# A change to a kernel

A Trainium2 kernel in raw Bass. Each change is traced through the code before it is run; then its result is given, and at the end why.

## The inputs

From the reference program:

~~~python
D_MODEL = 1024
BATCH = 1
SEQ = 256
DEPTH = 4
N_MIXERS = 3
EPS = 1e-6
SB_HEAD_DIM = 64
SB_HEADS = D_MODEL // SB_HEAD_DIM
Q_BLOCK = 128
CHUNK = 128
SG_WIDTH = D_MODEL
SG_GROUPS = 8
SG_HEAD_DIM = SG_WIDTH // SG_GROUPS
SSM_GROUP = 16
SSM_GROUPS = D_MODEL // SSM_GROUP
SSM_STATE = 64
DT_MIN = 1e-3
DT_MAX = 1e-1
D_FF = 2816
CONV_K = 3
N_A = (DEPTH + 2) // 3
N_B = (DEPTH + 1) // 3
N_C = DEPTH // 3
DEPTH_2 = 1
HEAD_DIM = 64
ROPE_DIM = HEAD_DIM // 4
ROPE_THETA = 500000.0
NORM_EPS = 1e-6
ATTN_SCALE = HEAD_DIM ** -0.5
NSA_HEADS = 8
NSA_GROUPS = 2
NSA_REP = NSA_HEADS // NSA_GROUPS
CMP_LEN = 32
CMP_STRIDE = 16
CMP_HIDDEN = 256
SEL_BLOCK = 64
SEL_TOPN = 8
WINDOW = 512
WIN_QBLOCK = 128
NSA_QCHUNK = 64
MOBA_HEADS = 8
MOBA_BLOCK = 256
MOBA_TOPK = 3
MOBA_QCHUNK = 16
PAD_MULT = 256
D_FF_2 = ((-(-8 * D_MODEL // 3)) + 255) // 256 * 256
PLE_DIM = 256
IN_COLS = sum(IN_SPLITS)
IN_CUTS = tuple(int(c) for c in np.cumsum(IN_SPLITS)[:-1])
def setup_inputs(seed=0):
    out = dict(first_inputs(seed))
    for name, value in second_inputs(seed + 1).items():
        if name != "x":
            out[name + "_2"] = value
    return out
def setup_inputs(seed=0):
    import zlib
    import numpy as np
    out = dict(_drawn_inputs(seed))
    spreads = {}
    factors = {'sg_norm_g': 2.926,
     'ssm_lam_re': 8.0,
     'ssm_log_dt': 2.749,
     'ssm_b_re': 3.601,
     'ssm_b_im': 3.583,
     'ssm_c_re': 3.63,
     'ssm_c_im': 3.501,
     'ffn_conv_b': 4.392,
     'nsa_q_gain_2': 6.33,
     'nsa_kc_gain_2': 8.0,
     'nsa_ks_gain_2': 8.0,
     'nsa_kw_gain_2': 8.0,
     'nsa_pe_k_2': 8.0,
     'nsa_pe_v_2': 3.957,
     'moba_q_gain_2': 6.347,
     'moba_k_gain_2': 7.138,
     'g_ple_2': 3.645}
    for name, (base, spread) in spreads.items():
        noise = np.random.default_rng([zlib.crc32(name.encode()), seed]).standard_normal(out[name].shape)
        drawn = base * np.exp(spread * noise) if base else spread * noise
        out[name] = __import__('jax').numpy.asarray(drawn.astype(out[name].dtype))
    for name, factor in factors.items():
        out[name] = (out[name] * factor).astype(out[name].dtype)
    return out
~~~

## The kernel

This version passes the check below. Parts that the changes do not touch are left out, as marked.

~~~python
from contextlib import ExitStack
import numpy as np
import concourse.bass as bass
from concourse import mybir
ALU = mybir.AluOpType
ACT_F = mybir.ActivationFunctionType
AX = mybir.AxisListType
F32 = mybir.dt.float32
F32R = mybir.dt.float32r
I32 = mybir.dt.int32
P = 128
T = 256
# ... lines 13 to 19 left out
NHL = 3
MAGIC = 12582912.0
SCALE = 64 ** -0.5
SEMAPHORE = {name: of for of, names in {
    "s5_prep_dve": ("s5_int", "s5_scale", "s5_par", "s5_kd", "s5_rden"),
    "s5_prep_pool": ("s5_exponent", "s5_angle", "s5_den", "s5_rows", "s5_param", "s5_iota", "s5_table", "s5_mult", "s5_bmul", "s5_bp",
                     "s5_emul", "s5_e0", "s5_e", "s5_d", "s5_zero"),
    "trig_act": ("s5_sin", "s5_abs", "s5_cos", "nsa_sin", "nsa_abs", "nsa_cos"),
    "nsa_prep_dve": ("nsa_turn", "nsa_pos", "nsa_angle", "pos_zero", "nsa_rot"),
    "const_pool": ("const", "nsa_const", "fg2", "ws_masked"),
# ... lines 30 to 36 stand in the diff
    "cmp_pe": ("dup_out", "ht_turned", "c_kv", "c_tab", "c_scores", "c_turned", "c_out"),
    "cmp_dve": ("kt2", "fl_in", "fl_cut", "hid", "kc_raw", "vc", "c_step", "kc_mean", "rope_kc", "kc", "bd", "sc_top", "c_prob", "cmp_out"),
    "cmp_act": ("fh_cut", "ht", "kc_sq", "sc_exp", "c_pc"),
    "heads_dve": ("head_out", "head_ss", "turn_mean", "vv_n", "qt_dve", "mix_out"),
    "heads_act": ("kcv", "head_sq", "qt_act", "vv_m", "mix_sig"),
    "merge_dve": ("gate_mul", "gate_sum"),
    "soft_dve": ("a_max", "a_nmax", "a_recip", "a_scale"),
    "stick_dve": ("zm", "zl", "m_sum"),
    "stick_act": ("z_exp", "ln1p", "w_exp"),
    "resid_dve": ("x_half", "x_new"),
# ... lines 47 to 59 left out
    def up(self, name, *key, by=1):
        of = SEMAPHORE.get(name, name)
        n = self.count.get(of, 0) + by
        self.count[of] = n
        assert self.value.get((name, key), n if self.final else None) == (n if self.final else None), (name, key)
        self.value[name, key] = n
        return self.handle.get(of), by
    def on(self, name, *key):
        return SEMAPHORE.get(name, name), self.value[name, key] if self.final else 0
# ... lines 69 to 71 left out
    def then_inc(self, sem, by):
        return self
# ... lines 74 to 77 left out
    def wait_ge(self, name, value):
        if self.e is not None and self.seen.get(name, 0) < value:
            self.seen[name] = value
            self.e.wait_ge(self.sig.handle[name], value)
# ... lines 82 to 113 left out
def carve(ar, off, *dims):
    n = int(np.prod(dims))
    v = ar[:, off:off + n]
    if len(dims) == 2:
        v = v.rearrange("p (a b) -> p a b", b=dims[1])
    elif len(dims) == 3:
        v = v.rearrange("p (a b c) -> p a b c", b=dims[1], c=dims[2])
    elif len(dims) == 4:
        v = v.rearrange("p (a b c d) -> p a b c d", b=dims[1], c=dims[2], d=dims[3])
    return v
def rows(w, r0, n, c0, c1):
    return w[r0:r0 + n * P, c0:c1].rearrange("(k p) n -> p k n", p=P)
def weight_plan(A):
# ... lines 127 to 141 left out
        up, dn = (A["ffn_w_up"][l], A["ffn_w_down"][l]) if l < 4 else (A["w_ffn_in_2"][0], A["w_ffn_out_2"][0])
# ... lines 143 to 145 left out
                    tile(("up", l, s, blk), rows(up, 0, 8, s * DFF + blk * 256, s * DFF + (blk + 1) * 256), 8, 256)
# ... lines 147 to 162 left out
    def second():
        win = A["w_in_2"][0]
        tile(("kc",), rows(win, 0, 8, 512, 768), 8, 256)
        for name, c0 in (("qm", 1304), ("km", 1816), ("vm", 2328), ("qn", 0), ("kvn", 768)):
# ... lines 167 to 186 left out
class Net:
    def __init__(self, nc, A, out, stack):
        self.nc, self.A, self.out = nc, A, out
        self.sig = Signals()
        self.up, self.on = self.sig.up, self.sig.on
# ... lines 192 to 201 left out
        self.ar = sb("arena", [P, 10240])
        self.ar2 = sb("arena2", [P, 9216])
# ... lines 204 to 218 left out
        self.jk = carve(self.ar, 8192, 2, D)
        self.cst = carve(self.ar2, 8192, 7, P)
        self.wsS = carve(self.ar2, 7168, 8, P)
        self.wsT = carve(self.ar2, 6144, 8, P)
# ... lines 223 to 242 left out
    def cut_hi(self, ac, key, ahead=NHL - 1):
# ... lines 244 to 334 left out
    def add_residual(self, dv, st, nxt, key):
# ... lines 336 to 350 left out
        self.rstd(dv, nxt, 1)
    def rstd(self, dv, st, t):
# ... lines 353 to 368 left out
        po.affine_select(out=self.ident[:, :], in_=self.ident[:, :], compare_op=ALU.not_equal, fill=1.0, base=0,
                         pattern=[[-1, P]], channel_multiplier=1).then_inc(*self.up("const", "ident"))
        po.memset(self.nones[:, :], -1.0).then_inc(*self.up("const", "nones"))
        po.wait_ge(*self.on("const", "nones"))
        po.affine_select(out=self.ntri[:, :], in_=self.nones[:, :], compare_op=ALU.is_ge, fill=0.0, base=0,
                         pattern=[[-1, P]], channel_multiplier=1).then_inc(*self.up("const", "ntri"))
        po.memset(self.hpi[:, :], float(np.pi / 2)).then_inc(*self.up("const", "hpi"))
        po.memset(self.mhalf[:, :], -0.5).then_inc(*self.up("const", "mhalf"))
    def setup_sp(self, sp):
# ... lines 378 to 382 left out
        pst = self.ar[:, 0:P]
        sp.dma_start(pst[0:64, :], self.A["norm_g"].rearrange("a b (k p) -> (a b k) p", p=P)).then_inc(*self.up("gains_in", by=16))
    def gains_pe(self, pe):
        pe.wait_ge(*self.on("gains_in"))
        pe.wait_ge(*self.on("const", "ident"))
        pe.transpose(self.B[0][:, 0:64], self.ar[0:64, 0:P], self.ident[0:64, 0:64]).then_inc(*self.up("gains_turned"))
# ... lines 389 to 403 left out
    def diag(self, st):
        return carve(self.ar, 2048, 2, P) if st == "second" else carve(self.ar, 8192, 2, P)
    def wait_x(self, e, st, t, j, half=False):
        if st == "stick0":
            e.wait_ge(*self.on(f"x_in{t}{j}"))
        elif half:
# ... lines 410 to 412 left out
    def norm_act(self, ac, st, gcol, more=None):
# ... lines 414 to 452 left out
    def diag_dve(self, dv, st, t):
        rs, dg = self.small("rs" + st, 6), self.diag(st)
        dv.wait_ge(*self.on("rstd", st, t))
# ... lines 456 to 458 left out
    def rstd_pool(self, po, st):
        rs = self.small("rs" + st, 6)
        for t in range(2):
# ... lines 462 to 464 left out
            po.tensor_tensor(rs[:, t:t + 1], rs[:, 2 + t:3 + t], self.mhalf[:, 0:1], ALU.pow).then_inc(*self.up("rstd", st, t))
# ... lines 466 to 491 left out
    def conv_buf(self, blk):
        return carve(self.ar, (blk % 2) * 1024, 4, 256)
    def gate_buf(self, blk):
        return carve(self.ar, 2048 + (blk % 2) * 512, 2, 256)
    def prod_buf(self, blk):
        return carve(self.ar, 3072 + (blk % 2) * 512, 2, 256)
# ... lines 498 to 504 left out
                    w = self.tile(pe, "up", l, s, blk)
# ... lines 506 to 522 left out
    def ffn_act(self, ac, l, hook=None):
# ... lines 524 to 597 left out
    def stick_bufs(self):
        m, w, ln = ([self.ar[:, o + 384 * i:o + 384 * i + 384] for i in range(n)] for o, n in ((6144, 4), (7680, 4), (9216, 2)))
        return carve(self.ar, 0, 8, 256), carve(self.ar, 2048, 8, 256), carve(self.ar, 4096, 2, D), (m, ln, w)
# ... lines 601 to 606 left out
    def stick_pe(self, pe, st, early=None):
# ... lines 608 to 649 left out
        def values(p):
# ... lines 651 to 657 left out
            elif 1 <= p < 5:
# ... lines 659 to 691 left out
    def stick_act(self, ac, st, early=None):
# ... lines 693 to 702 left out
        def fill(what, *key):
            if what == "proj":
                self.cut_hi(ac, ("proj", st, key[0]))
            elif what == "qk":
# ... lines 707 to 786 left out
    def stick_pool(self, po, st, early=None):
# ... lines 788 to 862 left out
    def gating_bufs(self):
        return (carve(self.ar, 0, 8, 256), carve(self.ar, 2048, 2, D), carve(self.ar, 4096, 8, P), carve(self.ar, 5120, 2, D),
                [self.ar[:, 7168 + i * 256:7424 + i * 256] for i in range(3)])
# ... lines 866 to 931 left out
    def gating_pool(self, po):
        ss, rs = self.small("ssg", 2), self.small("rsg", 2)
        po.wait_ge(*self.on("vg_mean"))
        po.tensor_tensor(rs, ss, self.mhalf[:, 0:2], ALU.pow).then_inc(*self.up("vg_rstd"))
    def gating_dve(self, dv, nxt):
# ... lines 937 to 961 left out
        for s in range(4):
            self.cut_lo(dv, ("gu", s))
            if s == 0:
                dv.wait_ge(*self.on("vg_rstd"))
# ... lines 966 to 974 left out
    def s5_views(self):
        v = [carve(self.ar2, 4608 + 32 * i, 32) for i in range(12)]
# ... lines 977 to 984 left out
        k["row"] = [self.ar2[0:32, 4096 + P * i:4096 + P * i + P] for i in range(4)]
        return k
    def s5_prep_bufs(self):
        a, a2 = self.ar, self.ar2
        return {"br": carve(a2, 5120, 32, 16), "bi": carve(a2, 5632, 32, 16), "Bp": a2[:, 0:4096].rearrange("p (q c i h) -> p q c i h", q=32, c=2, i=4),
                "bm": [carve(a2, 7168 + 512 * i, 32, 16) for i in range(4)], "T": carve(a, 4096, 32, 2, 64),
                "tm": [carve(a2, 2048 * i, 32, 64) for i in range(2)],
                "c": [carve(a, 4096 + 1024 * i, 8, 2, 64) for i in range(2)], "E0": [carve(a, 6144 + 1024 * i, 32, 32) for i in range(2)],
                "e0": [carve(a, 8192 + 512 * i, 32, 16) for i in range(2)], "em": [carve(t, 0, 32, 16) for t in (self.em, self.p2)],
                "TT": a[:, 4096:6144].rearrange("p (j q i n) -> p j q i n", j=4, q=4, i=4), "KP": carve(a2, 8192, 8, 4, 32), "DE": carve(a2, 8192, 8, 32),
                "KT": a[:, 9216:10240].rearrange("p (j d n) -> p j d n", j=8, d=4),
                "BM": [a[:, 6144 + 1024 * i:7168 + 1024 * i] for i in range(2)]}
    def s5_in(self):
        return self.ar2[:, 0:4096].rearrange("p (j q c s) -> p j q c s", j=8, q=4, c=2)
    def s5_out(self):
        return self.ar2[:, 4096:8192].rearrange("p (c q d h) -> p c q d h", c=2, q=32, d=4)
# ... lines 1001 to 1003 left out
    def s5_params_pool(self, po):
# ... lines 1005 to 1059 left out
        sq, p2 = carve(self.ar2, 4992, 2, 32), k["p2"]
# ... lines 1061 to 1079 left out
        po.dma_start(self.s5w.rearrange("j p n -> p j n")[:, :, 0:512],
                     self.ar[:, 4096:8192].rearrange("p (j n) -> p j n", j=8)).then_inc(*self.up("s5w_tab", by=16))
# ... lines 1082 to 1105 left out
    def s5_powers_pool(self, po):
# ... lines 1107 to 1119 left out
        po.memset(self.ar[:, 4096:6144], 0.0).then_inc(*self.up("s5_zero"))
# ... lines 1121 to 1177 left out
    def s5_prep_act(self, ac, l):
# ... lines 1179 to 1187 left out
        def at1(blk):
            if blk + 1 in self.S5_B:
# ... lines 1190 to 1193 left out
                for hf in range(2):
                    j = 2 * (blk - self.S5_K - 1) + hf
                    ac.wait_ge(*(self.on("s5_turned", 1, blk, hf) if blk in self.S5_B else self.on("s5_turned", 1, self.S5_K, 0)))
                    for g in range(2):
                        ins = ac.activation(b["BM"][hf].rearrange("p (a g h) -> p a g h", a=32, g=2)[:, :, g, :],
                                            self.ar2[:, 512 * j:512 * j + 512].rearrange("p (a h) -> p a h", h=16), ACT_F.Copy, scale=par6[:, g:g + 1])
# ... lines 1200 to 1217 left out
    def s5_prep_dve(self, dv, l):
# ... lines 1219 to 1226 left out
        def at0(blk):
            if blk == 1:
                dv.wait_ge(*self.on("s5_turned", 0, 1, 0))
                dv.tensor_copy(self.ar2[:, 4608:4704], self.B[0][:, 0:96]).then_inc(*self.up("prep_out", 0, 1))
# ... lines 1231 to 1251 left out
        def at1(blk):
# ... lines 1253 to 1255 left out
            if blk in self.S5_B:
                for hf in range(2):
                    j = 2 * (blk - self.S5_B[0]) + hf
                    dv.wait_ge(*self.on("s5_turned", 1, blk, hf))
                    ins = dv.tensor_copy(self.ar2[:, 512 * j:512 * j + 512], banks[hf][:, :])
# ... lines 1261 to 1280 left out
            if blk == self.S5_KP:
                dv.wait_ge(*self.on("s5_turned", 1, blk, 0))
                for hf in range(2):
                    ins = dv.tensor_copy(b["KP"][:, 4 * hf:4 * hf + 4, :, :].rearrange("p j q n -> p (j q n)"), banks[hf][:, :])
                ins.then_inc(*self.up("prep_out", 1, blk))
        return at0 if l == 0 else at1
    def s5_bufs(self):
        a = self.ar
        r = {"t": [carve(a, 6144 + 512 * i, 4, 2, 64) for i in range(2)], "z": [carve(a, 7168 + 512 * i, 4, 2, 64) for i in range(2)],
             "cz": [carve(a, 8192 + 512 * i, 4, 2, 64) for i in range(2)], "sz": [carve(a, 9216 + 512 * i, 4, 2, 64) for i in range(2)],
# ... lines 1291 to 1301 stand in the diff
    def glu_bank(self, hf, c, t):
        return self.B[4 - 4 * hf + 2 * t + c]
    def s5_pe(self, pe):
        U4, _, R = self.s5_bufs()
        B = self.B
        def u_slot(s):
            w = self.tile(pe, "su", s)
            if s >= 2:
                pe.wait_ge(*self.on("u_act", s - 2))
                pe.wait_ge(*self.on("u_dve", s - 2))
            if s == 0:
                ins = self.feat_major_pair(pe, w, B[4], "s5")
            else:
                for m in range(2):
                    ins = self.feat_major(pe, w, m, 8, B[4 + s % 2][:, m * 256:(m + 1) * 256], self.xh, self.xl)
            ins.then_inc(*self.up("tile", "su", s))
        def drive(j):
            pe.wait_ge(*self.on("u_masked", j))
            pe.wait_ge(*self.on("prep_out", 1, self.S5_B[-1]))
            if j >= 2:
                pe.wait_ge(*self.on("bu", j - 2))
            for qq in range(4):
                for c in range(2):
                    for g in range(2):
                        o = B[j % 2][64 * g:64 * g + 64, (2 * qq + c) * 64:(2 * qq + c + 1) * 64]
                        ins = pe.matmul(o, self.s5_in()[:, j, qq, c, :], R["um"][j % 2][:, g, qq, :], start=True, stop=True)
            ins.then_inc(*self.up("drive", j))
        def read_out(j):
            toep, xc = self.s5_toep(j), self.s5_xc(j)
            cz, sz = R["cz"][j % 2], R["sz"][j % 2]
            def y(qq, i):
# ... lines 1333 to 1341 left out
            pe.wait_ge(*self.on("cz", j))
            pe.wait_ge(*self.on("sz_im", j))
            for c in range(2):
                for src in (cz, sz):
# ... lines 1346 to 1369 left out
        drive(0)
        drive(1)
        u_slot(2)
        drive(2)
        u_slot(3)
        drive(3)
        for j in range(8):
            read_out(j)
            if j < 4:
                drive(j + 4)
            if j in (4, 6):
                glu(0, (j - 4) // 2, 0)
        glu(1, 0, 0)
        glu(1, 1, 0)
        for hf in range(2):
            glu(hf, 1, 1)
            glu(hf, 0, 1)
# ... lines 1387 to 1394 stand in the diff
    def s5_load_toep(self, ac, j):
        for jj in range(4):
            ac.wait_ge(*self.on(f"s5w_t{jj}", 1))
        if j >= 2:
            ac.wait_ge(*self.on("y", j - 2))
        ac.dma_start(self.s5_toep(j).rearrange("p q i n -> p (q i n)"), self.s5w[j, :, 512:1024]).then_inc(*self.up(f"toep_in{j % 2}", j, by=16))
    def s5_expand(self, ac, j):
        _, par6, _ = self.s5_masks()
        ac.wait_ge(*self.on("s5_e", 3, 1))
        if j >= 2:
            ac.wait_ge(*self.on("y", j - 2))
        for c in range(2):
            for g in range(2):
                ins = ac.activation(self.s5_xc(j)[c][:, :, g, :], self.s5_out()[:, c, 4 * j:4 * j + 4, :, :].rearrange("p q d h -> p (q d) h"),
                                    ACT_F.Copy, scale=par6[:, g:g + 1])
        ins.then_inc(*self.up("s5_xc", j))
# ... lines 1411 to 1417 stand in the diff
    def s5_masked(self, ac, j):
        U4, _, R = self.s5_bufs()
        par, _, _ = self.s5_masks()
        ac.wait_ge(*self.on("u_act", j // 2))
        ac.wait_ge(*self.on("u_dve", j // 2))
        ac.wait_ge(*self.on("drive", j - 2))
        for g in range(2):
            ins = ac.activation(R["um"][j % 2][:, g, :, :], U4[:, j, :, :], ACT_F.Copy, scale=par[:, g:g + 1])
        ins.then_inc(*self.up("u_masked", j))
    def s5_unfold(self, e, s, own):
        U4, _, _ = self.s5_bufs()
        e.wait_ge(*self.on("tile", "su", s))
        for qq in own:
            for i in range(4):
                src = self.B[4 + s % 2][32 * qq:32 * qq + 32, :].rearrange("p (m c i) -> p m c i", m=2, i=4)[:, :, :, i]
                dst = U4[32 * i:32 * i + 32, 2 * s:2 * s + 2, qq, :]
                ins = e.activation(dst, src, ACT_F.Copy) if own[0] == 0 else e.tensor_copy(dst, src)
        ins.then_inc(*self.up("u_act" if own[0] == 0 else "u_dve", s))
    def s5_act(self, ac):
        _, yT, R = self.s5_bufs()
        B = self.B
        def gelu(n):
# ... lines 1440 to 1445 left out
        for j in range(3):
            self.s5_load_tab(ac, j)
# ... lines 1448 to 1451 left out
        self.cut_hi(ac, ("su", 1))
        self.s5_expand(ac, 0)
        self.s5_unfold(ac, 1, (0, 1))
        self.s5_magnitudes(ac, 0)
        self.s5_magnitudes(ac, 1)
        self.cut_hi(ac, ("su", 2))
        self.s5_expand(ac, 1)
        self.s5_unfold(ac, 2, (0, 1, 2))
        self.s5_load_tab(ac, 3)
        self.cut_hi(ac, ("su", 3))
# ... lines 1462 to 1467 stand in the diff
            if j == 3:
# ... lines 1469 to 1478 stand in the diff
                self.s5_masked(ac, j + 6)
            if j % 2 and j != 3:
                gelu(j // 2)
            if j == 4:
                self.cut_hi(ac, ("glu", 0, 0, 0))
            if j == 6:
                self.cut_hi(ac, ("glu", 0, 1, 0))
        self.cut_hi(ac, ("glu", 1, 0, 0))
        self.cut_hi(ac, ("glu", 1, 1, 0))
        for hf in range(2):
            self.cut_hi(ac, ("glu", hf, 1, 1))
            self.cut_hi(ac, ("glu", hf, 0, 1))
            for t in range(2):
                g = self.ar[:, 4096 + 512 * (2 * hf + t):4608 + 512 * (2 * hf + t)]
                ac.wait_ge(*(self.on("tile", "glu", hf, 1, 1) if t else self.on("glu_first", hf, 1, 1)))
                ac.activation(g, self.glu_bank(hf, 1, t)[:, :], ACT_F.Sigmoid).then_inc(*self.up("glu_gate", hf, t))
    def s5_pool(self, po):
        U4, _, R = self.s5_bufs()
        par, _, _ = self.s5_masks()
        for j in range(4):
            po.wait_ge(*self.on("u_act", j // 2))
            po.wait_ge(*self.on("u_dve", j // 2))
            if j >= 2:
                po.wait_ge(*self.on("drive", j - 2))
            po.tensor_tensor(R["um"][j % 2].rearrange("p g q c -> p g (q c)"),
                             U4[:, j, :, :].rearrange("p q c -> p (q c)").unsqueeze(1).to_broadcast([P, 2, 256]),
                             par.unsqueeze(2).to_broadcast([P, 2, 256]), ALU.mult).then_inc(*self.up("u_masked", j))
        for h in range(8):
            po.wait_ge(*(self.on("z_in", h + 1) if h < 7 else self.on("cz", 7)))
            po.wait_ge(*self.on("scan", h))
            if h >= 2:
                po.wait_ge(*self.on("y", h - 2))
            po.tensor_tensor(R["sz"][h % 2][:, :, 1, :], R["z"][h % 2][:, :, 0, :], self.s5_tab(h)[:, :, 1, :],
                             ALU.mult).then_inc(*self.up("sz_im", h))
    def s5_dve(self, dv, nxt):
        U4, yT, R = self.s5_bufs()
        mag4, B = self.s5_views()["mag4"], self.B
        def turn_in(n):
# ... lines 1517 to 1520 left out
            dv.wait_ge(*self.on("drive", n))
# ... lines 1522 to 1526 left out
        def turned(n):
            z, (t1, t2) = R["z"][n % 2], R["t"]
            dv.wait_ge(*self.on("bu", n))
            if n >= 2:
                dv.wait_ge(*self.on("cz", n - 2))
                dv.wait_ge(*self.on("sz_im", n - 2))
            dv.tensor_tensor(z[:, :, 0, :], t1[:, :, 0, :], t2[:, :, 1, :], ALU.add)
            dv.tensor_tensor(z[:, :, 1, :], t1[:, :, 1, :], t2[:, :, 0, :], ALU.subtract).then_inc(*self.up("z_in", n))
        def scan(n):
# ... lines 1536 to 1538 left out
            dv.tensor_tensor_scan(z, self.s5_mag(n).rearrange("p q c t -> p (q c t)"), z, 0.0, ALU.mult, ALU.add).then_inc(*self.up("scan", n))
        def turn_out(n):
            dv.wait_ge(*self.on("scan", n))
# ... lines 1542 to 1545 left out
            dv.tensor_tensor(R["cz"][n % 2], z, tab[:, :, 0:1, :].to_broadcast([P, 4, 2, 64]), ALU.mult).then_inc(*self.up("cz", n))
# ... lines 1547 to 1557 left out
        scan(0)
# ... lines 1559 to 1561 left out
        for n in range(2, 9):
            if n < 8:
                turn_in(n)
            scan(n - 1)
# ... lines 1566 to 1583 left out
        for hf in range(2):
            self.cut_lo(dv, ("glu", hf, 1, 1))
            self.cut_lo(dv, ("glu", hf, 0, 1), 2 - hf)
            for t in range(2):
                g = self.ar[:, 4096 + 512 * (2 * hf + t):4608 + 512 * (2 * hf + t)]
# ... lines 1589 to 1601 left out
        self.rstd(dv, nxt, 1)
    def nsa_views(self):
        a2 = self.ar2
        v = {"CM": carve(a2, 5632, 3, P), "CM2": carve(a2, 6016, 2, 16), "GG": carve(a2, 6048, 6, 64), "ROT": carve(a2, 6432, 2, 2, 8),
             "ROTC": carve(a2, 6464, 2, 8), "REP": carve(a2, 6480, 8, 16), "BDM": carve(a2, 6608, 8), "DUP": carve(a2, 6624, 2, P),
             "PE_T": carve(a2, 6880, 2, 16), "W2": carve(a2, 6912, 2, 2, 64), "PST": carve(a2, 7168, 2, P), "BD": carve(a2, 7424, 8, 64),
             "KC": carve(a2, 7936, 2, 64), "VC": carve(a2, 8064, 2, 64), "KCT": carve(a2, 5376, 32), "HID": carve(a2, 8208, 2, 2, 30),
             "SCR": carve(a2, 8336, 256), "PS": carve(a2, 8600, 2, 256), "FG": carve(self.ar, 6144, D), "FG2": carve(self.ar, 7168, D)}
# ... lines 1610 to 1629 left out
        po.affine_select(out=diag, in_=diag, compare_op=ALU.is_ge, fill=NEG, base=0, pattern=[[0, 2], [-1, P]], channel_multiplier=1)
        po.affine_select(out=CM2, in_=CM2, compare_op=ALU.is_ge, fill=NEG, base=-31, pattern=[[P, 2], [-16, 16]], channel_multiplier=1)
        po.affine_select(out=REP[0:16, :, :], in_=REP[0:16, :, :], compare_op=ALU.not_equal, fill=1.0, base=0,
                         pattern=[[0, 8], [-1, 16]], channel_multiplier=1)
        po.affine_select(out=BDM, in_=BDM, compare_op=ALU.is_ge, fill=0.0, base=0, pattern=[[-16, 8]],
                         channel_multiplier=1).then_inc(*self.up("nsa_const", "half"))
        po.wait_ge(*self.on("nsa_const", "half"))
        po.memset(CM2[:, :, 15:16], NEG)
        po.affine_select(out=BDM, in_=BDM, compare_op=ALU.is_ge, fill=0.0, base=15, pattern=[[16, 8]], channel_multiplier=-1)
# ... lines 1639 to 1712 left out
    def final_rstd_pool(self, po):
        rs = self.small("rsf", 4)
        po.wait_ge(*self.on("fn", 1))
        po.tensor_tensor(rs[:, 2:4], rs[:, 0:2], self.mhalf[:, 0:2], ALU.pow).then_inc(*self.up("fn_rstd"))
# ... lines 1717 to 1736 left out
    def fn_junk(self, o):
        at = (0, 512, 1024, 1536, 1792, 2048)
        return self.ar[:, at[o]:at[o + 1]]
    def final_norm_dve(self, dv):
# ... lines 1741 to 1746 left out
        dv.wait_ge(*self.on("fn_rstd"))
# ... lines 1748 to 1757 left out
    HEADS = (("qm", 12, 8), ("km", 20, 8), ("qn", 0, 8), ("kvn", 8, 4))
    SQ_USE = {(name, t): 2 * i + t for i, name in enumerate(("qm", "km", "qn", "kvn")) for t in range(2)}
    SQ_KEY = [(name, t) for name in ("qm", "km", "qn", "kvn") for t in range(2)]
    BLOCK_BANKS = {"qm": (2, 3), "km": (0, 1), "vm": (6, 7), "qn": (2, 3), "kvn": (0, 1)}
    QT_OUT = {3: ("qt_dve", 4), 4: ("qt_act", 5), 5: ("qt_dve", 6), 6: ("qt_act", 7), 0: ("qt_dve", 7), 1: ("qt_act", 7), 2: ("qt_dve", 7)}
# ... lines 1763 to 1765 left out
    def mix_views(self):
        a, a2 = self.ar, self.ar2
        v = {"QK": carve(a, 0, 2, 28, 64), "VV": carve(a, 3584, 2, 12, 64), "GT": carve(a, 5120, 2, 24),
             "SQ": [carve(a, 5184 + 512 * i, 8, 64) for i in range(3)], "RSQ": carve(a, 6720, 2, 28), "RSC": carve(a, 6784, 4, 256), "RSN": carve(a2, 4608, 4, 192),
             "QT": carve(a2, 0, 14, 256), "KT2": carve(a2, 3584, 2, 2, 256), "kcv": carve(a, 9216, 2, 256),
             "fh": self.oh[:, :, :].rearrange("p a b -> p (a b)"), "fl": self.ol[:, :, :].rearrange("p a b -> p (a b)"),
             "HT": a2[0:30, 4096:4608], "GTF": a2[0:24, 5376:5632], "OA": carve(a, 5248, 2, 16, 64), "SC": carve(a, 9600, 2, 2, 4 * 16), "PC": carve(a, 9856, 2, P),
             "PB": [a[:, 7296 + 384 * i:7680 + 384 * i] for i in range(3)], "PTB": [a[:, 8448 + 384 * i:8832 + 384 * i] for i in range(3)],
             "GZ": [[carve(a, 2048 * br + 512 * s, 2, 256) if 4 * br + s < 7 else carve(a2, 3584, 2, 256) for s in range(4)] for br in range(2)]}
# ... lines 1775 to 1781 left out
    def second_pe(self, pe):
        N, V, B = self.nsa_views(), self.mix_views(), self.B
        QK, QT, VV = V["QK"], V["QT"], V["VV"]
        def block(name):
            bk = self.BLOCK_BANKS[name]
            for s in range(2):
                w = self.tile(pe, name, s)
                if s == 0:
                    if name == "km":
                        pe.wait_ge(*self.on("kcv"))
                    if name in ("qn", "kvn"):
                        pe.wait_ge(*self.on("head_out", {"qn": "qm", "kvn": "km"}[name], 1))
# ... lines 1794 to 1799 left out
        for c in range(2):
            for g in range(2):
                ins = pe.matmul(B[4 + c][:, g * 256:(g + 1) * 256], N["DUP"][:, g, :], V["kcv"][:, c, :], start=True, stop=True)
# ... lines 1803 to 1805 left out
        block("qn")
        block("kvn")
        pe.wait_ge(*self.on("fl_cut"))
        self.heads_turn_pe(pe, V, 3, ("rope_moba",))
        self.heads_turn_pe(pe, V, 4, ("rope_moba",))
        self.heads_turn_pe(pe, V, 5, ("vv_m", 0))
        self.heads_turn_pe(pe, V, 6, ("vv_m", 1))
        w = self.tile(pe, "mix")
        pe.wait_ge(*self.on("head_out", "qn", 1))
# ... lines 1815 to 1817 left out
        self.attend_pe(pe, N, V)
# ... lines 1819 to 1824 left out
    def heads_turn_pe(self, pe, V, p, done):
        pe.wait_ge(*self.on(*done))
        for k in range(2):
            for t in range(2):
                j = 2 * p + k
                ins = pe.transpose(self.B[self.QT_OUT[p][1]][:, k * 256 + t * P:k * 256 + (t + 1) * P],
                                   V["QK"][:, t, 2 * j:2 * j + 2, :].rearrange("p a b -> p (a b)"), self.ident[:, :])
        ins.then_inc(*self.up("qt_turned", p))
# ... lines 1833 to 1865 left out
    def attend_pe(self, pe, N, V):
# ... lines 1867 to 1901 left out
        def c_turn():
            pe.wait_ge(*self.on("ht"))
            pe.wait_ge(*self.on("qt_dve", 2))
# ... lines 1905 to 1907 left out
        def c_hidden():
            pe.wait_ge(*self.on("hid"))
            pe.wait_ge(*self.on("w2_in1"))
            for c in range(2):
                for g in range(2):
                    for hf in range(2):
                        ins = pe.matmul(side[0:15, (2 * c + g) * 64:(2 * c + g) * 64 + 64], N["HID"][:, c, hf, g * 15:g * 15 + 15],
                                        N["W2"][:, c, hf, :], start=(hf == 0), stop=(hf == 1))
            ins.then_inc(*self.up("c_kv"))
        def c_tables():
            pe.wait_ge(*self.on("kc"))
            pe.transpose(side[:, 0:16], N["KC"][0:16, :, :].rearrange("p a b -> p (a b)"), self.ident[0:16, 0:16])
            pe.matmul(side[:, 128:256], N["REP"][0:16, :, :].rearrange("p a b -> p (a b)"), N["VC"][0:16, :, :].rearrange("p a b -> p (a b)"),
                      start=True, stop=True).then_inc(*self.up("c_tab"))
        def c_scores():
            pe.wait_ge(*self.on("bd"))
            pe.wait_ge(*self.on("qt_dve", 0))
            pe.wait_ge(*self.on("qt_act", 1))
            for t in range(2):
                o = side[:, t * P:(t + 1) * P].rearrange("p (g r c) -> p g r c", g=2, r=4)
                for r in range(4):
                    ins = pe.matmul(o[:, :, r, :], QT[:, r, t * P:(t + 1) * P], N["KCT"].rearrange("p (g c) -> p g c", g=2),
# ... lines 1930 to 1936 left out
        def c_values(t):
            pe.wait_ge(*(self.on("cmp_out", 0) if t else self.on("ol", "y", 3)))
            pe.matmul(side[:, :], V["PC"][:, t, :], N["BD"].rearrange("p a b -> p (a b)"), start=True,
                      stop=True).then_inc(*self.up("c_out", t))
        def compress(c, i):
            w = self.tile(pe, "cmp", c, i)
            pe.wait_ge(*self.on("qt_act", 6))
# ... lines 1944 to 1948 left out
        def gate(i, m):
            if m == 0:
                self.w_gate = self.tile(pe, "gz", i)
                pe.wait_ge(*(self.on("gz_out", i - 1) if i else self.on("qt_dve", 5)))
# ... lines 1953 to 1961 left out
        for n in range(28):
# ... lines 1963 to 1966 left out
            elif n < 20:
# ... lines 1968 to 1975 left out
            if n == 24:
                w2 = self.tile(pe, "mup", 2)
                pe.wait_ge(*self.on("a_max", 22))
                self.merge_pe(pe, w2, 2, 0)
            if 2 <= n < 26:
                middle(n - 2)
            if n >= 4:
                back(n - 4)
            if n == 0:
                mix_turn()
# ... lines 1986 to 1992 stand in the diff
                c_hidden()
            if n == self.C_TABLES:
                c_tables()
            if n == self.C_SCORES:
                c_scores()
            if n == self.C_PC:
                c_turned()
            if n in self.Y_SIDE:
                p = self.Y_SIDE[n]
                pe.wait_ge(*self.on("a_norm", {2: 3, 3: 7, 0: 19}[p]))
# ... lines 2003 to 2010 left out
    def second_act(self, ac):
        N, V, B = self.nsa_views(), self.mix_views(), self.B
# ... lines 2013 to 2015 left out
        def squares(name, h0, n):
            bk = self.BLOCK_BANKS[name]
            ac.wait_ge(*self.on("tile", name, 1))
            for t in range(2):
# ... lines 2020 to 2024 left out
                if name == "qn":
                    ac.activation(sq.rearrange("p (r g) d -> p r g d", g=2), b.rearrange("p (g r d) -> p r g d", g=2, r=4),
                                  ACT_F.Square).then_inc(*self.up("head_sq", name, t))
                elif name == "kvn":
# ... lines 2029 to 2032 left out
        def qt(p):
            ac.wait_ge(*self.on("qt_turned", p))
            ac.activation(V["QT"][:, 2 * p:2 * p + 2, :], B[self.QT_OUT[p][1]][:, :].rearrange("p (a b) -> p a b", b=256),
                          ACT_F.Copy).then_inc(*self.up("qt_act", p))
# ... lines 2037 to 2044 left out
        ac.activation(V["fh"][:, 0:960], self.ar2[:, 4608:5568], ACT_F.Copy).then_inc(*self.up("fh_cut"))
# ... lines 2046 to 2050 left out
        cuts("qn")
        squares("qn", 0, 8)
        cuts("kvn")
        self.heads_turn_act(ac, V, 4)
        self.heads_turn_act(ac, V, 6)
        squares("kvn", 8, 4)
# ... lines 2057 to 2059 left out
        self.attend_act(ac, N, V)
# ... lines 2061 to 2067 left out
    def heads_turn_act(self, ac, V, p):
        ac.wait_ge(*self.on("qt_turned", p))
        ac.activation(V["QT"][:, 2 * p:2 * p + 2, :], self.B[self.QT_OUT[p][1]][:, :].rearrange("p (a b) -> p a b", b=256),
                      ACT_F.Copy).then_inc(*self.up("qt_act", p))
    def attend_act(self, ac, N, V):
# ... lines 2073 to 2077 left out
        for n in range(28):
# ... lines 2079 to 2100 left out
            if n == self.C_HIDDEN + 1:
                ac.wait_ge(*self.on("kc_raw"))
                ac.activation(N["SCR"][0:16, 0:128].rearrange("p (a b) -> p a b", b=64), N["KC"][0:16, :, :],
# ... lines 2104 to 2135 left out
    def rope_heads(self, e, N, V, h0, n, name, out, scratch="RSC"):
        q_ = V["QK"][:, :, h0:h0 + n, :]
        c, s = (N["ROT"][:, i, :, :].unsqueeze(2).to_broadcast([P, 2, n, 8]) for i in range(2))
        u = [V[scratch][:, i, 0:16 * n].rearrange("p (t h d) -> p t h d", t=2, d=8) for i in range(4)]
        e.wait_ge(*self.on("nsa_rot"))
        self.rope(e, q_[:, :, :, 0:8], q_[:, :, :, 8:16], c, s, u, name, out)
    def scale_heads(self, e, V, h0, n):
        for t in range(2):
            q_ = V["QK"][:, t, h0:h0 + n, :]
            ins = e.tensor_tensor(q_, q_, V["RSQ"][:, t, h0:h0 + n].unsqueeze(2).to_broadcast([P, n, 64]), ALU.mult)
# ... lines 2146 to 2152 stand in the diff
                ins = po.tensor_tensor(r, r, self.mhalf[:, 0:n], ALU.pow)
            ins.then_inc(*self.up("turn_rstd", h0))
# ... lines 2155 to 2164 stand in the diff
    def second_dve(self, dv, nxt):
        N, V, B = self.nsa_views(), self.mix_views(), self.B
        QK, GG = V["QK"], N["GG"]
        def cuts(name):
            for s in range(2):
                self.cut_lo(dv, (name, s))
        def heads(name, h0, n, t, gi):
            b = B[self.BLOCK_BANKS[name][t]][:, :]
            dst = QK[:, t, h0:h0 + n, :]
            sq = V["SQ"][self.SQ_USE[name, t] % 3][:, 0:n, :]
            dv.wait_ge(*self.on("head_sq", name, t))
            if name == "qn":
                ins = dv.tensor_tensor(dst.rearrange("p (r g) d -> p r g d", g=2), b.rearrange("p (g r d) -> p r g d", g=2, r=4),
                                       GG[:, gi:gi + 1, :].unsqueeze(1).to_broadcast([P, 4, 2, 64]), ALU.mult)
            elif name == "kvn":
# ... lines 2180 to 2186 left out
            dv.tensor_reduce(V["RSQ"][:, t, h0:h0 + n], sq, AX.X, ALU.add).then_inc(*self.up("head_ss", name, t))
        def turn_mean(h0, n, last):
            rv = V["RSQ"][:, :, h0:h0 + n]
            dv.wait_ge(*self.on("head_ss", *last))
            dv.tensor_scalar(rv, rv, 1.0 / 64, EPS, ALU.mult, ALU.add).then_inc(*self.up("turn_mean", h0))
# ... lines 2192 to 2200 left out
        KT2, PE_T = V["KT2"], N["PE_T"]
# ... lines 2202 to 2210 left out
                    bias = PE_T[:, c, 8 * hf:8 * hf + 8].unsqueeze(2).to_broadcast([P, 8, 15])
                    ins = dv.tensor_tensor(V["FL"][:, c, 8 * hf:8 * hf + 8, g, :], kv[:, :, hf:hf + 15], bias, ALU.add)
        ins.then_inc(*self.up("fl_in"))
        self.cut_lo(dv, ("km", 1))
        dv.wait_ge(*self.on("fh_cut"))
        dv.tensor_tensor(V["fl"][:, 0:960], self.ar2[:, 4608:5568], V["fh"][:, 0:960].bitcast(F32), ALU.subtract).then_inc(*self.up("fl_cut"))
        for t in range(2):
            heads("km", 20, 8, t, 4)
        turn_mean(12, 16, ("km", 1))
        cuts("vm")
# ... lines 2221 to 2226 stand in the diff
        for t in range(2):
# ... lines 2228 to 2234 stand in the diff
            self.cut_lo(dv, ("mup", i))
            for s in range(2):
                gz = V["GZ"][0][i - 1 + s]
                self.gate_dve(dv, V, i, s)
                dv.wait_ge(*self.on("gate_mul", i, s))
                dv.tensor_tensor(gz, gz, V["GZ"][1][i - 1 + s], ALU.add).then_inc(*self.up("gate_sum", i - 1 + s))
            if i == 3:
                self.cut_lo(dv, ("proj", "second", 0))
            for s2 in (i - 1, i):
# ... lines 2244 to 2249 left out
    def heads_turn_dve(self, dv, V, p):
        dv.wait_ge(*self.on("qt_turned", p))
        dv.tensor_copy(V["QT"][:, 2 * p:2 * p + 2, :],
                       self.B[self.QT_OUT[p][1]][:, :].rearrange("p (a b) -> p a b", b=256)).then_inc(*self.up("qt_dve", p))
# ... lines 2254 to 2260 left out
    def attend_dve(self, dv, N, V):
        B, side, OA = self.B, self.B[7], V["OA"]
        cmf = N["CM"].rearrange("p a b -> p (a b)")
        KC, SCR, sc16 = N["KC"], N["SCR"], V["sc16"]
# ... lines 2265 to 2270 left out
        for n in range(29):
# ... lines 2272 to 2281 left out
            if n == 1:
                dv.wait_ge(*self.on("mix_turned"))
                dv.tensor_copy(V["GT"], B[3][:, 0:48].rearrange("p (t c) -> p t c", t=2)).then_inc(*self.up("mix_out"))
                dv.memset(N["KCT"], 0.0).then_inc(*self.up("c_step", 10))
# ... lines 2286 to 2289 left out
            if n - 1 == self.C_TURN:
                dv.wait_ge(*self.on("ht_turned"))
                dv.tensor_copy(N["HID"], side[:, 0:128].rearrange("p (c h n) -> p c h n", c=2, h=2)[:, :, :, 0:30]).then_inc(*self.up("hid"))
            if n - 1 == self.C_HIDDEN:
# ... lines 2294 to 2296 left out
                dv.tensor_copy(N["VC"][0:15, :, :], bv[:, 1, :, :]).then_inc(*self.up("vc"))
# ... lines 2298 to 2301 left out
            if n == self.C_ROPE:
                dv.wait_ge(*self.on("kc_rstd"))
                step(dv.tensor_tensor(k_, k_, rsq.unsqueeze(2).to_broadcast([16, 2, 64]), ALU.mult), 1)
                step(dv.tensor_tensor(k_, k_, N["GG"][0:16, 5:6, :].to_broadcast([16, 2, 64]), ALU.mult), 2)
                c, s = (N["ROTC"][0:16, i:i + 1, :].to_broadcast([16, 2, 8]) for i in range(2))
                u = [SCR[0:16, 130 + 16 * i:146 + 16 * i].rearrange("p (a b) -> p a b", b=8) for i in range(4)]
                self.rope(dv, k_[:, :, 0:8], k_[:, :, 8:16], c, s, u, "rope_kc", ("kc",))
            if n - 1 == self.C_TABLES:
                dv.wait_ge(*self.on("c_tab"))
                for g in range(2):
                    dv.tensor_copy(N["KCT"][64 * g:64 * g + 64, 16 * g:16 * g + 16], side[64 * g:64 * g + 64, 0:16])
                for g in range(2):
                    ins = dv.tensor_tensor(N["BD"][:, 4 * g:4 * g + 4, :], side[:, 128 + g * 64:192 + g * 64].unsqueeze(1).to_broadcast([P, 4, 64]),
                                           N["BDM"][:, 4 * g:4 * g + 4].unsqueeze(2).to_broadcast([P, 4, 64]), ALU.mult)
                ins.then_inc(*self.up("bd"))
            if n - 1 == self.C_SCORES:
                dv.wait_ge(*self.on("c_scores"))
                for t in range(2):
                    ins = dv.tensor_tensor(sc16[:, 8 * t:8 * t + 8, :], side[:, P * t:P * t + P].rearrange("p (r c) -> p r c", c=16),
                                           N["CM2"][:, t:t + 1, :].to_broadcast([P, 8, 16]), ALU.add)
# ... lines 2322 to 2335 left out
            elif n < 20 and n % 2 == 0:
# ... lines 2337 to 2384 left out
    def ple_bufs(self):
        return carve(self.ar, 512, 2, D), carve(self.ar, 2560, 2, D)
# ... lines 2387 to 2465 left out
    def gpsimd(self, po):
        self.setup_pool(po)
        self.rstd_pool(po, "stick0")
        self.stick_pool(po, "stick0", self.early_pool(po))
        self.rstd_pool(po, "ffn0")
        self.s5_params_pool(po)
        self.rstd_pool(po, "gate")
        self.gating_pool(po)
        self.rstd_pool(po, "ffn1")
        self.s5_powers_pool(po)
        self.rstd_pool(po, "s5")
        self.s5_pool(po)
        self.rstd_pool(po, "ffn2")
        self.rstd_pool(po, "stick1")
        self.stick_pool(po, "stick1")
        self.rstd_pool(po, "ffn3")
        self.nsa_prep_pool(po)
        self.rstd_pool(po, "second")
        self.final_rstd_pool(po)
        self.second_pool(po)
        self.rstd_pool(po, "ffn4")
        self.rstd_pool(po, "ple")
# ... lines 2488 to 2512 left out
    def vector(self, dv):
        self.lo_done = 0
        self.rstd(dv, "stick0", 0)
        self.gains_dve(dv)
        self.rstd(dv, "stick0", 1)
# ... lines 2518 to 2598 left out
~~~

## The check

Each version is built for the chip and then run in the instruction-level simulator with its race detector on. The run must end, and the outputs must be finite and agree with the reference within bounds. A version can fail by a data race, a semaphore race, a deadlock, NaN or inf, wrong values, a read of memory that it has not written, or a refusal by the build. The simulator fills memory that was never written with NaN and refuses most reads of bytes that still belong to an earlier tile.

## Change 1, to the kernel above

~~~diff
--- before.py
+++ after.py
@@ -30,7 +30,7 @@
     "gating_dve": ("vg_mean", "vg_sq1", "vg_scaled", "sg_mid", "sg_prod"),
     "gating_act": ("vg", "vg_sq", "gu_out"),
     "norm_dve": ("part", "scaled", "x_norm", "fn", "fn_sum"),
-    "rstd_pool": ("rstd", "fn_rstd", "vg_rstd", "turn_rstd", "kc_rstd", "heads_scaled", "rope_pool", "rope_pool2", "rope_moba", "rope_nsa"),
+    "rstd_pool": ("rstd", "fn_rstd", "vg_rstd", "turn_rstd", "kc_rstd", "heads_scaled", "rope_pool", "rope_pool2", "rope_pool3", "rope_moba", "rope_nsa"),
     "prep_turned_pe": ("gains_turned", "cv_turned", "ws_turned", "s5_turned", "pe_turned", "p_turned"),
     "prep_out_dve": ("gains", "gains2", "conv_in", "sg_ws", "prep_out"),
     "mix_pe": ("mix_turned",),
@@ -1291,11 +1291,11 @@
              "um": [a[:, 3072 + 512 * i:3584 + 512 * i].rearrange("p (g q c) -> p g q c", g=2, q=4) for i in range(2)]}
         return carve(a, 0, 8, 4, 64), a[:, 2048:2560].rearrange("p (a b) -> p a b", b=256), r
     def s5_tab(self, j):
-        return carve((self.ar2, self.ar2, self.ar)[j % 3], (8192, 8704, 2560)[j % 3], 4, 2, 64)
+        return carve(self.ar if j == 2 else self.ar2, (8192, 8704, 2560)[j] if j < 3 else 512 * (j - 1), 4, 2, 64)
     def s5_toep(self, j):
         return carve(self.ar, 4096 + 512 * (j % 2), 4, 4, 32)
     def s5_mag(self, j):
-        return carve(self.ar2, 512 * j, 4, 2, 64)
+        return carve(self.ar2, 512 * (j % 2), 4, 2, 64)
     def s5_xc(self, j):
         return [(t[:, 0:512] if j % 2 else self.ar[:, 5120 + 512 * c:5632 + 512 * c]).rearrange("p (a g h) -> p a g h", g=2, h=16)
                 for c, t in enumerate((self.em, self.p2))]
@@ -1387,8 +1387,7 @@
     def s5_load_tab(self, ac, j):
         ac.wait_ge(*self.on("s5w_tab"))
         if j >= 3:
-            ac.wait_ge(*self.on("cz", j - 3))
-            ac.wait_ge(*self.on("sz_im", j - 3))
+            ac.wait_ge(*self.on("drive", j - 1))
         else:
             ac.wait_ge(*self.on("s5_toep", 1, 1))
         ac.dma_start(self.s5_tab(j).rearrange("p q c t -> p (q c t)"), self.s5w[j, :, 0:512]).then_inc(*self.up(f"tab_in{j % 3}", j, by=16))
@@ -1411,7 +1410,7 @@
     def s5_magnitudes(self, ac, j):
         _, par6, _ = self.s5_masks()
         mg, m4 = self.s5_mag(j), self.s5_views()["mag4"]
-        ac.wait_ge(*self.on("drive", j))
+        ac.wait_ge(*(self.on("scan", j - 2) if j >= 2 else self.on("drive", j)))
         for c in range(2):
             ac.activation(mg[:, :, c, 1:64], m4[:, 4 * j:4 * j + 4].unsqueeze(2).to_broadcast([P, 4, 63]), ACT_F.Copy)
         ac.activation(mg[:, :, :, 0], par6[:, 0:1].unsqueeze(2).to_broadcast([P, 4, 2]), ACT_F.Copy, scale=0.0).then_inc(*self.up("s5_mag", j))
@@ -1462,6 +1461,7 @@
         self.s5_magnitudes(ac, 2)
         self.s5_masked(ac, 4)
         self.s5_unfold(ac, 3, (0, 1, 2))
+        self.s5_load_tab(ac, 4)
         self.s5_magnitudes(ac, 3)
         self.s5_masked(ac, 5)
         for j in range(8):
@@ -1469,10 +1469,10 @@
                 gelu(1)
             if j < 6:
                 self.s5_load_toep(ac, j + 2)
-            if j < 4:
-                self.s5_load_tab(ac, j + 4)
             if j < 6:
                 self.s5_expand(ac, j + 2)
+            if j < 3:
+                self.s5_load_tab(ac, j + 5)
             if j < 4:
                 self.s5_magnitudes(ac, j + 4)
             if j < 2:
@@ -1986,7 +1986,9 @@
             if n in self.TURN:
                 p = self.TURN[n]
                 pe.wait_ge(*self.on("ht"))
-                self.heads_turn_pe(pe, V, p, (("rope_nsa",), ("qt_dve", 0), ("qt_act", 1))[p])
+                if p == 2:
+                    pe.wait_ge(*self.on("rope_nsa", 1))
+                self.heads_turn_pe(pe, V, p, (("rope_nsa", 0), ("qt_dve", 0), ("qt_act", 1))[p])
             if n == self.C_TURN:
                 c_turn()
             if n == self.C_HIDDEN:
@@ -2146,7 +2148,7 @@
         return ins
     def second_pool(self, po):
         N, V = self.nsa_views(), self.mix_views()
-        for h0, n in ((12, 16), (0, 12)):
+        for h0, n in ((12, 16), (0, 8), (8, 4)):
             po.wait_ge(*self.on("turn_mean", h0))
             for t in range(2):
                 r = V["RSQ"][:, t, h0:h0 + n]
@@ -2155,10 +2157,12 @@
             po.wait_ge(*self.on("turn_rstd", h0))
             self.scale_heads(po, V, h0, n).then_inc(*self.up("heads_scaled", h0))
             po.wait_ge(*self.on("heads_scaled", h0))
-            if h0:
+            if h0 == 12:
                 self.rope_heads(po, N, V, 12, 16, "rope_pool", ("rope_moba",))
+            elif h0 == 0:
+                self.rope_heads(po, N, V, 0, 8, "rope_pool2", ("rope_nsa", 0), "RSN")
             else:
-                self.rope_heads(po, N, V, 0, 12, "rope_pool2", ("rope_nsa",), "RSN")
+                self.rope_heads(po, N, V, 8, 4, "rope_pool3", ("rope_nsa", 1), "RSN")
         po.wait_ge(*self.on("kc_mean"))
         rsq = N["SCR"][0:16, 128:130]
         po.tensor_tensor(rsq, rsq, self.mhalf[0:16, 0:2], ALU.pow).then_inc(*self.up("kc_rstd"))
@@ -2221,6 +2225,7 @@
         cuts("qn")
         for t in range(2):
             heads("qn", 0, 8, t, 0)
+        turn_mean(0, 8, ("qn", 1))
         cuts("kvn")
         self.heads_turn_dve(dv, V, 3)
         self.heads_turn_dve(dv, V, 5)
@@ -2228,7 +2233,7 @@
             heads("kvn", 8, 4, t, 1)
             bv = B[t][:, :].rearrange("p (a k h d) -> p a k h d", a=2, k=2, h=2)
             dv.tensor_copy(V["VV"][:, t, 0:4, :].rearrange("p (a h) d -> p a h d", h=2), bv[:, :, 1, :, :]).then_inc(*self.up("vv_n", t))
-        turn_mean(0, 12, ("kvn", 1))
+        turn_mean(8, 4, ("kvn", 1))
         self.cut_lo(dv, ("mix",))
         self.attend_dve(dv, N, V)
         for i in (1, 3):
~~~

### Trace

1. The hunks, in order.
- SEMAPHORE: "rope_pool3" joins `rstd_pool`, a Pool counter.
- `s5_tab(j)`: j=0,1 stay at ar2 8192 and 8704, j=2 at ar 2560. j=3..7 move to ar2 1024, 1536, 2048, 2560, 3072. `s5_mag(j)` shrinks from eight slots to two, ar2 0 and 512.
- `s5_load_tab`: for j>=3 the waits on `cz` and `sz_im` of j-3 become one on `drive` j-1.
- `s5_magnitudes`: for j>=2 it waits `scan` j-2 instead of `drive` j.
- `s5_act`: load 4 moves ahead of the loop; loads 5, 6, 7 come at j=0, 1, 2, after `s5_expand`.
- `attend_pe`: turn 0 waits `rope_nsa` 0, and turn 2 also waits `rope_nsa` 1.
- `second_pool`: groups (12,16), (0,8), (8,4), the last two sharing scratch RSN. `second_dve`: `turn_mean(0,8)` after the qn heads, `turn_mean(8,4)` after the kvn heads.

2. Does a new table slot land on live data? `s5_in` is `ar2[:, 0:4096]`, split by j into blocks of 512; `drive(j)` reads block j. Table 3 at 1024 is block 2, table 4 is block 3, table 7 at 3072 is block 6. The load waits `drive` j-1, thus 2, 3 and 6: exactly the reader of that block. The last table ends at 3584, below `s5_out` at 4096. `drive` waits `prep_out` for `S5_B[-1]`, so the copies into those blocks are finished too. ACT's BM activations in `at1` also read blocks of ar2 during preparation; their results feed the copies into those blocks, which `drive` awaits by `prep_out`, and loads 0 to 2 already waited `s5_toep` 1,1 on the same queue. The middle of that chain is left out.

3. Do the magnitudes collide? `s5_mag` 0 and 1 wait `drive` 0 and 1, which free blocks 0 and 1. `s5_mag` 2 rewrites slot 0 after `scan` 0, whose instruction reads `self.s5_mag(n)`. `s5_mag` 7 rewrites slot 1 after `scan` 5. Tables start at 1024, so the two slots touch no table. Each slot's single reader is therefore awaited before its rewrite.

4. Can two DMAs share `tab_in{j % 3}` while both are in flight? The Trainium skill's DMA page warns that a wait for 16 can be met by increments mixed from two DMAs on one semaphore. Loads 0, 3, 6 share `tab_in0`. The old `cz` 0 wait ordered load 3 after load 0; it is gone. Load 3 now waits `drive` 2, and `drive(2)` has `pe.wait_ge(*self.on("bu", j - 2))`, that is `bu` 0, raised by DVE's `turn_in(0)`. That function's body is partly left out, but t1 and t2 are made there from the drive bank and the table, since `turned` only adds and subtracts them after `bu`. So table 0 was awaited before `bu` 0. Load 6 waits `drive` 5, hence `bu` 3, hence table 3. Load 7 goes `drive` 6, `bu` 4, table 4. Increments of the next load come only after the earlier count was reached and its wait passed.

5. Do the old tables' readers still need protection? Table 0 is read by `turn_out(0)` and by Pool's `sz_im` 0, but nothing rewrites 8192 within the S5 phase now. Dropping both waits removes no needed order. Pool reads table h after `z_in` h+1 (for h=7 after `cz` 7) and `scan` h, both DVE events later than DVE's own table wait.

6. Is there a cycle? ACT order: load 3 (`drive` 2), cut su 3, mag 2 (`scan` 0), masked 4, unfold 3, load 4 (`drive` 3), mag 3 (`scan` 1), masked 5, then the loop.
`scan` 0 before mag 2: the old load 3 stood before cut su 3 and waited `cz` 0 and `sz_im` 0, both after `scan` 0. So `scan` 0 is reachable with nothing later from ACT.
`scan` 1: DVE trip n=2 does `turn_in(2)` (drive 2, table 2) and then `scan(1)` (mag 1); both are supplied. Load 4: `drive` 3 needs Pool's `u_masked` 3, `bu` 1 and `u_slot(3)`, and ACT's unfold 3 already needed `u_slot(3)`.
Loop j=0: `y` 0 needs `cz` 0 and `sz_im` 0. Load 5 needs `drive` 4, which needs `u_masked` 4 (done) and `bu` 2. Mag 4 needs `scan` 2, from trip n=3: table 3, `drive` 3, mag 2, all earlier.
Loop j=2: load 7 needs `drive` 6, which needs `u_masked` 6 (issued at j=0) and `bu` 4 (table 4). Mag 6 needs `scan` 4, in trip n=5 with table 5.
Loop j=3: mag 7 needs `scan` 5, trip n=6, with table 6 and mag 5 issued at j=1. Every wait points backward.

7. Who writes ar2 3072 after S5? Pool reads table 7 there for `sz_im` 7, where formerly only `scan` 7 read a neighbouring slot. `read_out(7)` waits `sz_im` 7, and gelu and the GLU follow. A later writer is ACT's `heads_turn_act(ac, V, 6)`, into QT at ar2 3072, and it stands behind those results.

8. Are the split heads disjoint? Turn p takes heads 4p to 4p+3, so turns 0 and 1 need heads 0–7 (`rope_nsa` 0) and turn 2 heads 8–11 (`rope_nsa` 1). Turn 1 waits `qt_dve` 0, which follows turn 0. While Pool scales heads 0–7 of QK and RSQ, DVE writes heads 8–11. The operands name different elements, and `mhalf[:, 0:n]` needs at most 16 columns, as before.

9. RSN is ar2 4608 to 5376, inside the region that `fh_cut` and `fl_cut` read (4608:5568). Does the earlier rope touch it too soon? DVE waits `fh_cut`, issues `fl_cut`, then the km and qn heads, then `turn_mean(0,8)`. ScalarE/VectorE queues are strict FIFO by the Trainium skill's PSUM page, and `turn_mean` waits `head_ss` from reduces that follow `fl_cut`. Pool waits `turn_mean` 0 before anything of that group. Second use of RSN: group (8,4) waits `turn_rstd` 8 and `heads_scaled` 8, both later counts on the `rstd_pool` counter than `rope_nsa` 0. Since that count cannot be reached without the earlier increments, the first rope's reads are over. The Q7 caveat about cores does not bite, as each core keeps its own partitions.

10. OA spans ar 5248 to 7296 and covers RSQ at 6720, which group 1 still reads. Could `cmp_out` write head 7 of t=1 first, since `c_scores` needs only turns 0 and 1? DVE waits `kc_rstd` at C_ROPE, and Pool raises it after all three groups, on the same counter. It cannot overtake.

11. Names: `turn_mean` keys 12, 0, 8 are raised and awaited once each; "rope_pool3" avoids reusing the keys of "rope_pool2". A keyless `on("rope_nsa")` in left-out lines would break the build; none is printed. Does group (8,4) wait in a cycle? DVE's `heads_turn_dve` 3 and 5 before it need `rope_moba` and `vv_m`, not the new groups.

12. Weighing: no printed line leads to a fault. The riskiest new access is the table DMA into `s5_in` blocks with a shared `tab_in` semaphore; `ac.wait_ge(*self.on("drive", j - 1))`, with `drive`'s wait on `bu` j-2, closes both. The forecast is a pass, the remaining doubt lying in left-out lines.

Verdict before the run: it passes the check (chance of passing: 85 in 100).

### Result

The version failed with a semaphore race.

~~~text
SemaphoreRace: PE (I-10757) waits for semaphore $200 u_masked >= 4, which can be met by Pool (I-1047) (incremented it to 4) and also by Activation (I-2145) (incremented it to 5): on hardware the wait may pass after either.
~~~

## Trying a fix

The message names one counter raised by two engines: `s5_pool` raises `u_masked` to 1 to 4 for j=0 to 3, and ACT's `s5_masked(4)` raises it to 5. PE's wait for 4 stands in `drive(3)`. Before the change, load 3 waited `sz_im` 0, which Pool raises only after its four masks, so ACT's 5 came after the 4. The change replaced that wait by `drive` 2, which needs only `u_masked` 2, count 3; `scan` 0 and the waits inside `s5_masked(4)` also order nothing after Pool's fourth mask. A repair can put ACT's increment to 5 after Pool's 4. A wait on `u_masked` 3 in `s5_masked` does so at the handover, leaving the new load order alone. Later masks follow on ACT. No other printed counter shows this slip.

~~~diff
--- before.py
+++ after.py
@@ -1421,4 +1421,6 @@
         ac.wait_ge(*self.on("u_dve", j // 2))
         ac.wait_ge(*self.on("drive", j - 2))
+        if j == 4:
+            ac.wait_ge(*self.on("u_masked", 3))
         for g in range(2):
             ins = ac.activation(R["um"][j % 2][:, g, :, :], U4[:, j, :, :], ACT_F.Copy, scale=par[:, g:g + 1])
~~~

ACT's increment to 5 now follows Pool's increment to 4, so neither PE's wait nor the new one can be met out of turn. No cycle arises: Pool's mask 3 needs `u_act` 1, `u_dve` 1 and `drive` 1, all earlier than `drive` 2, which ACT already awaits. No count or space changes. The remaining risk is a second fault hidden behind this one, in left-out readers of the moved tables or in the split heads. Chance of passing: 84 in 100.

The patched version passed the check.

The run confirms that the added wait on `u_masked` 3 ends the race and that no second fault shows in the check; the patched version was not run on a chip. The patch cures the fault and keeps the whole change. It gives up some overlap: ACT's mask 4, in `um` slot 0, may no longer run beside Pool's mask 3, in slot 1. Placing `s5_masked(ac, 4)` behind load 4, which waits `drive` 3, looks like another cure, but was not tested.

## Why change 1 failed

The rule is that of counting semaphores: an increment that could meet a `>=` wait in place of one it counts must be ordered after that wait or after the increments it counted. The deleted `sz_im` wait gave the second order by way of Pool's program order. On a chip a count does not say who raised it, so `drive(3)` could multiply stale data from `um` slot 1; whether timing gets there was not run.

The trace in hindsight. Step 5 went wrong: "Dropping both waits removes no needed order." It asked only about readers of table 0, and treated the deleted `sz_im` wait as guarding nothing but that slot.

Step 4 asked the right question, whether increments can be mixed on one semaphore, but only for `tab_in`. Step 6 listed "masked 4" and Pool's `u_masked` 3 within one paragraph without comparing their order. `up("u_masked", j)` stands in both `s5_pool` and `s5_masked`, and `drive` j-2 gives `drive` 1 for Pool's j=3 against `drive` 2 for Activation's j=4; together they showed the gap. Load 4's wait on `drive` 3 comes after `s5_masked(ac, 4)`, too late to help.

Step 7 also errs in "formerly only `scan` 7 read a neighbouring slot": 3072 is exactly old slot 6, which `scan` 6 read, while `scan` 7 read the next slot, at 3584. Step 12's "no printed line leads to a fault" rests on step 5 and is false with it.

To carry over. When a change removes or moves a wait, list every increment that came behind it, on its own queue or through it on another, on a semaphore that is also raised from elsewhere. Check that each such increment is still ordered after every wait that does not count it, or after the increments which that wait counts.
